# A change to a kernel

A Trainium2 kernel in raw Bass. Each change is traced through the code before it is run; then its result is given, and at the end why.

## The inputs

From the reference program:

~~~python
D_MODEL = 1024
BATCH = 1
SEQ = 512
DEPTH = 2
N_MIXERS = 2
HEAD_DIM = 128
N_MAIN_HEADS = 12
N_MEM_HEADS = 4
N_MEM = 256
INNER = (N_MAIN_HEADS + N_MEM_HEADS) * HEAD_DIM
MAIN_W = N_MAIN_HEADS * HEAD_DIM
MEM_W = N_MEM_HEADS * HEAD_DIM
RET_KEY_DIM = HEAD_DIM // 2
BLOCK_Q = 128
RET_CHUNK = 128
ROPE_BASE = 10000.0
EPS = 1e-6
NEG = -1e30
FOX_IN = 3 * MAIN_W + N_MAIN_HEADS + MEM_W + INNER
RET_IN = 2 * N_MAIN_HEADS * RET_KEY_DIM + MAIN_W + MEM_W + INNER
N_FOX = len(range(0, DEPTH, N_MIXERS))
N_RET = len(range(1, DEPTH, N_MIXERS))
DEPTH_2 = 1
CHUNK = 64
CONV_A_GROUPS = 8
CONV_A_GROUP_DIM = D_MODEL // 16
CONV_A_DIM = CONV_A_GROUPS * CONV_A_GROUP_DIM
CONV_A_WIDTH = 3
DN_HEADS = 4
DN_HEAD_DIM = D_MODEL // 8
DN_DIM = DN_HEADS * DN_HEAD_DIM
DN_CONV_WIDTH = 4
MIX_DIM = CONV_A_DIM + DN_DIM
IN_PROJ_DIM = 3 * CONV_A_DIM + 4 * DN_DIM + 2 * DN_HEADS
N_GROUPS = 4
EXPERTS_PER_GROUP = 8
N_EXPERTS = N_GROUPS * EXPERTS_PER_GROUP
TOP_K = 2
def setup_inputs(seed=0):
    out = dict(first_inputs(seed))
    for name, value in second_inputs(seed + 1).items():
        if name != "x":
            out[name + "_2"] = value
    return out
def setup_inputs(seed=0):
    import zlib
    import numpy as np
    out = dict(_drawn_inputs(seed))
    spreads = {}
    factors = {'mem_norm_g': 6.966}
    for name, (base, spread) in spreads.items():
        noise = np.random.default_rng([zlib.crc32(name.encode()), seed]).standard_normal(out[name].shape)
        drawn = base * np.exp(spread * noise) if base else spread * noise
        out[name] = __import__('jax').numpy.asarray(drawn.astype(out[name].dtype))
    for name, factor in factors.items():
        out[name] = (out[name] * factor).astype(out[name].dtype)
    return out
~~~

## The kernel

This version passes the check below. Parts that the changes do not touch are left out, as marked.

~~~python
import concourse.bass as bass
from concourse import mybir
from contextlib import ExitStack
F32 = mybir.dt.float32
F32R = mybir.dt.float32r
I32 = mybir.dt.int32
ALU = mybir.AluOpType
ACT = mybir.ActivationFunctionType
AX = mybir.AxisListType
P = 128
S = 512
D = 1024
NT = S // P
KD = D // P
NM = 256
# ... lines 16 to 27 left out
N_F, N_BA, N_R, N_END = 0, 12, 20, 56
# ... lines 29 to 52 left out
def make_schedule():
    panels, steps, units = [], [], []
    def panel(kind, n, **meta):
        panels.append(dict(kind=kind, n=n, first=len(steps), **meta))
        for c in range(n):
            steps.append(dict(kind=kind, c=c, n=n, panel=len(panels) - 1, slots=[], **meta))
    for layer in range(2):
# ... lines 60 to 64 left out
        for g in range(8):
            mem = g < 2
            for h in range(2):
                for i in range(NT):
                    kind = "mem" if mem else ("fox", "ret")[layer]
                    w = NM if mem else ((i + 1) * P if layer == 0 else (NT - i) * P)
                    units.append(dict(kind=kind, layer=layer, g=g, h=h, i=i, w=w, mem=mem,
                                      head=16 * layer + 2 * g + h))
# ... lines 73 to 106 left out
    for kind in ("cq", "ck", "cv"):
# ... lines 108 to 110 left out
        for kind in ("ah", "ac", "ab"):
# ... lines 112 to 117 left out
def program(nc, A, out):
    panels, steps, units = make_schedule()
# ... lines 120 to 129 left out
    for un in units:
# ... lines 131 to 169 left out
    with ExitStack() as ctx:
        top = [16512]
        def at(name, shape, dt=F32, offset=None):
            size = 4
            for n in shape[1:]:
                size *= n
            if offset is None:
                offset = top[0]
                top[0] += (size + 31) // 32 * 32
            t = nc.alloc_sbuf_tensor_at(name, shape, dt, offset=offset)
            return t, offset
        cst, _ = at("cst", [P, C_END])
        x, _ = at("x", [P, NT, D])
        gbc, o_gbc = at("gbc", [P, D])
        rope, _ = at("rope", [P, 2, S], offset=o_gbc)
        wn_raw, _ = at("wn_raw", [P, KD, N_END])
        wn_hi, _ = at("wn_hi", [P, KD, N_END], F32R)
        wn_lo, _ = at("wn_lo", [P, KD, N_END], F32R)
        st_, _ = at("stats", [P, 256])
        w_hi, o_w = at("w_hi", [P, SPLIT, PANEL], F32R)
        w_lo, _ = at("w_lo", [P, SPLIT, PANEL], F32R)
        w_raw, _ = at("w_raw", [P, RAW, PANEL])
        hT_hi, o_hT = at("hT_hi", [P, KD, S], F32R)
        hT_lo, _ = at("hT_lo", [P, KD, S], F32R)
        aux, o_aux = at("aux", [P, 2, 2, S])
        gbx, _ = at("gbx", [P, D], offset=o_aux)
        junk, _ = at("junk", [P, D], offset=o_hT + 24576)
        qT, o_q = at("qT", [P, 2, 2, S])
        kT, _ = at("kT", [P, 2, 2, S])
        v, _ = at("v", [P, 2, NT, 256])
        mT_hi, _ = at("mT_hi", [P, KD, NM], F32R, offset=o_q)
        mT_lo, _ = at("mT_lo", [P, KD, NM], F32R, offset=o_q + 4 * KD * NM)
        zs, _ = at("zs", [P, 2, 2, S])
        oT_hi, _ = at("oT_hi", [P, 2, 2, S], F32R)
# ... lines 204 to 209 stand in the diff
        tz, _ = at("tz", [P, S])
        assert top[0] + 2048 <= nc.sbuf_usable_end
        negc, _ = at("negc", [NMAIN, S], offset=top[0])
        xn, _ = at("xn", [P, 2, D], offset=o_s)
        sq, o_sq = at("sq", [P, S], offset=o_s + 4096)
        rt, _ = at("rt", [P, S], offset=top[0])
        gbr = aux[:].rearrange("p a b s -> p (a b) s")
        gq, _ = at("gq", [P, 4, S], offset=o_q)
        gk, _ = at("gk", [P, 4, S], offset=o_q + 8192)
        gv, _ = at("gv", [P, 4, S], offset=o_q + 16384)
        gz, _ = at("gz", [P, 4, S], offset=o_q + 24576)
        ya_hi, _ = at("ya_hi", [P, 4, S], F32R, offset=o_q + 32768)
        ya_lo, _ = at("ya_lo", [P, 4, S], F32R, offset=o_q + 40960)
        o_f = o_q + 49152
        hb, _ = at("hb", [P, 2, S], offset=o_f)
        sg, _ = at("sg", [P, 2, 520], offset=o_f + 4096)
        tz2, _ = at("tz2", [P, S], offset=o_f + 8256)
        sq2, _ = at("sq2", [P, 4, S], offset=o_f + 10304)
        gT, _ = at("gT", [4, S], offset=o_f)
        vn, _ = at("vn", [P, 4, S], offset=o_f)
        kg, _ = at("kg", [P, 4, S], offset=o_f + 8192)
        kd = gv
        dt_, _ = at("dt", [P, S], offset=o_f + 16384)
        dT, _ = at("dT", [P, S], offset=o_f + 18432)
        dt2, _ = at("dt2", [P, S], offset=o_hT + 16384)
# ... lines 235 to 240 stand in the diff
        TT, _ = at("TT", [P, 4, S], offset=o_hT + 8192)
        U, _ = at("U", [P, 4, S], offset=o_hT + 16384)
        LT, _ = at("LT", [P, 4, S], offset=o_hT + 24576)
        nw, iT, ob = T_, LT, gk
        SS, _ = at("SS", [P, 2, S], offset=o_hT + 16384)
        vnw, _ = at("vnw", [P, 2, S], offset=o_hT + 16384 + 4096)
        yb_hi, _ = at("yb_hi", [P, 4, S], F32R, offset=o_hT)
        yb_lo, _ = at("yb_lo", [P, 4, S], F32R, offset=o_hT + 8192)
        vecs = st_[:, 140:140 + V_END]
        rowc = st_[:, 205:205 + R_END]
        m_a, _ = at("m_a", [P, 6, PANEL], offset=o_aux)
        m_b, _ = at("m_b", [P, 8, PANEL], offset=o_w)
        o_m = o_aux + 4 * 6 * PANEL
        xs, _ = at("xs", [P, 2, D], offset=o_m)
        ys, _ = at("ys", [P, 2, S], offset=o_m + 8192)
        th, _ = at("th", [P, 2, 256], offset=o_hT)
        sg_, _ = at("msl", [P, 2, 256], offset=o_hT + 2048)
        mid, _ = at("mid", [P, 2, 256], offset=o_hT + 4096)
        mT, _ = at("mT", [P, 2, 256], offset=o_hT + 6144)
        xT, _ = at("xT", [P, 2, KD, P], offset=o_hT + 8192)
# ... lines 261 to 263 left out
        yg, _ = at("yg", [P, 2 * NT, D], offset=o_aux)
        rb, _ = at("rb", [P, 2048], offset=o_hT + 18432)
        rT_hi, _ = at("rT_hi", [P, KD, S], F32R, offset=o_hT + 16384)
        rT_lo, _ = at("rT_lo", [P, KD, S], F32R, offset=o_w + 49152)
        xn_b, _ = at("xn_b", [P, 2, D], offset=o_f)
        junk_r, _ = at("junk_r", [P, D], offset=o_s + 8192)
# ... lines 270 to 272 left out
        ti, _ = at("ti", [P, NT], I32, offset=oi)
        di, _ = at("di", [P, 8], I32, offset=oi + 32)
        yi, _ = at("yi", [P, 8], I32, offset=oi + 64)
        ix, _ = at("ix", [P, NB], I32, offset=oi + 96)
        ov, _ = at("ov", [P, NOV + 1], I32, offset=oi + 96 + 4 * NB)
        ix2, _ = at("ix2", [P, NPAIR], I32, offset=oi + 96 + 4 * NB + 4 * (NOV + 1))
# ... lines 279 to 310 left out
        PJ = [ctx.enter_context(nc.psum_tensor(f"PJ{i}", [P, D], F32)) for i in range(2)]
        PB = [ctx.enter_context(nc.psum_tensor(f"PB{i}", [P, S], F32)) for i in range(4)]
        PS, PT, PO = PB[0:2], PB[2], PB[3]
        def sem(name):
            return ctx.enter_context(nc.semaphore(name))
# ... lines 316 to 345 left out
        s_ready = sem("s_ready")
        s_read = sem("s_read")
# ... lines 348 to 352 left out
        v_done = sem("v_done")
# ... lines 354 to 358 left out
        ot_done = sem("ot_done")
# ... lines 360 to 372 left out
        g_tr, g_vn, g_kg, g_D, g_dT, g_kk, g_LT, g_bt, g_umm, g_uc, g_tmm, g_tup = [
            sem(n) for n in ("g_tr", "g_vn", "g_kg", "g_D", "g_dT", "g_kk", "g_LT", "g_bt", "g_umm", "g_uc", "g_tmm",
                             "g_tup")]
# ... lines 376 to 379 left out
        nr_mm, nr_sb = sem("nr_mm"), sem("nr_sb")
# ... lines 381 to 384 left out
        (r_mm, r_g, r_e, r_E, r_rk, r_dst, r_ov, r_tab, r_sc, r_ix, r_i2, r_set) = [
            sem(n) for n in ("r_mm", "r_g", "r_e", "r_E", "r_rk", "r_dst", "r_ov", "r_tab", "r_sc",
# ... lines 387 to 391 left out
        c_g = [sem(f"c_g{i}") for i in range(2 * NT)]
        c_x = sem("c_x")
        s_out = sem("s_out")
# ... lines 395 to 400 stand in the diff
            pe.matmul(dst, lh, rh, start=start, stop=False)
            pe.matmul(dst, lh, rl, start=False, stop=False)
            return pe.matmul(dst, ll, rh, start=False, stop=stop)
# ... lines 404 to 417 left out
        def _(sp):
# ... lines 419 to 470 left out
            def load_panel(e, j, n, full):
                one = slice(e, e + 1) if isinstance(e, int) else bass.ds(e, 1)
                sp.dma_start(m_slot(n), A["w_moe"][one, j].rearrange("o p n -> p (o n)")).then_inc(full, 16)
            sp.wait_ge(y_fin, 4)
            sp.wait_ge(mm_done, gdn_step)
            for n, (e, j) in enumerate(PANELS):
# ... lines 477 to 480 left out
                if n == 12:
                    sp.wait_ge(r_mm, 1)
# ... lines 483 to 507 left out
        def _(pool):
            pool.dma_start(gbc[:], A["gains"][2:3, :].broadcast_to([P, D])).then_inc(s_gain, 16)
            for L in range(2):
                if L == 1:
                    pool.wait_ge(ot_done, 16)
                    pool.wait_ge(t_copied, nsoft_of(0))
                    pool.wait_ge(v_done, 64)
# ... lines 515 to 517 left out
                    pool.wait_ge(s_read, 64)
# ... lines 519 to 526 left out
                for g in range(2, 8):
                    if L or g >= 4:
                        pool.wait_ge(s_read, 64 * L + 8 * (g - 1) if g >= 4 else 64 * L)
                    m = 2 * (g - 2)
                    dst = aux[:, g % 2, :, :]
# ... lines 532 to 536 left out
            pool.wait_ge(s_read, NUNIT)
# ... lines 538 to 541 left out
            pool.dma_start(gbr, A["scr_g"].partition_broadcast(P)).then_inc(d_gb, 16)
            n = 0
            pool.wait_ge(n_xn, tiles_before[6])
            for l in range(NLVL):
# ... lines 546 to 556 stand in the diff
            pool.dma_start(gbc[:], A["gains"][4:5, :].broadcast_to([P, D])).then_inc(s_gain, 16)
            pool.iota(ti[:], [[P, NT]], base=0, channel_multiplier=1).then_inc(r_set, 1)
            pool.memset(ix[:], S).then_inc(r_set, 1)
            pool.wait_ge(r_set, 2)
# ... lines 561 to 576 left out
            for par in range(2):
                pool.dma_start(ix[par * CAP:par * CAP + CAP, :],
# ... lines 579 to 608 left out
        def _(act):
# ... lines 610 to 617 left out
            def split_hi(n, j):
# ... lines 619 to 624 left out
                act.activation(w_hi[:, n % SPLIT, j * w:(j + 1) * w], w_raw[:, n % RAW, j * w:(j + 1) * w],
                               ACT.Copy).then_inc(hi_done, 1)
# ... lines 627 to 646 left out
            def norm_hi(n):
                kind, nt = NORMS[n]
                dst = mT_hi if kind == "mem" else hT_hi
                for q in range(2 * nt):
                    t, hf = q // 2, q % 2
                    act.wait_ge(n_tr, 2 * tiles_before[n] + q + 1)
                    act.activation(dst[:, 4 * hf:4 * hf + 4, t * P:(t + 1) * P],
                                   PB[q % 4][:].rearrange("p (a b) -> p a b", a=4), ACT.Copy).then_inc(n_hi, 1)
            def narrow_out(n, w):
                act.wait_ge(nr_mm, n + 1)
                act.activation(nT[0:w, :], PB[1][0:w, :], ACT.Copy).then_inc(nr_sb, 1)
# ... lines 658 to 662 left out
            def forget_out():
                act.wait_ge(f_cum, 1)
                act.activation(negc[:], PB[1][0:NMAIN, :], ACT.Copy, scale=-1.0).then_inc(f_neg, 1)
            def slot(k, layer):
# ... lines 667 to 671 left out
                if in_layer(k - 1, layer) and units[k - 1]["kind"] != "ret":
                    un = units[k - 1]
                    act.wait_ge(t_done, un["soft"] + 1)
                    if k - 1 >= 2:
                        act.wait_ge(v_done, k - 2)
                    act.activation(pT[:, (k - 1) % 2, 0:un["w"]], PT[:, 0:un["w"]], ACT.Copy).then_inc(t_copied, 1)
                if in_layer(k - 2, layer) and units[k - 2]["kind"] == "ret" and units[k - 2]["i"] == NT - 1:
                    un = units[k - 2]
                    act.wait_ge(o_dve, un["head"] + 1)
                    if un["ret"] >= 1:
                        act.wait_ge(og_used, un["ret"])
                    else:
                        act.wait_ge(t_copied, nsoft_of(1))
                        act.wait_ge(v_done, 64 + 16)
                    act.activation(sq[:], PO[:], ACT.Square).then_inc(o_act, 1)
                if in_layer(k - 3, layer) and units[k - 3]["kind"] == "ret" and units[k - 3]["i"] == NT - 1:
                    act.wait_ge(ms_done, units[k - 3]["ret"] + 1)
                    rsqrt(sq[:], PT[:], 1.0 / HD).then_inc(sd_done, 1)
            def evacuate(s):
# ... lines 691 to 695 left out
                if kind in ("cq", "ck", "cv"):
# ... lines 697 to 701 left out
                    act.activation(sg[:, m % 2, 3:3 + S], pj[:, 0:S], ACT.Copy).then_inc(freed_act, 1)
                    return
                if kind == "ah":
                    if st["half"]:
                        act.wait_ge(q_fin, 9 + c)
                    act.activation(hb[:, c, :], pj[:, 0:S], ACT.Copy).then_inc(freed_act, 1)
# ... lines 708 to 713 left out
                if kind == "kmT":
                    act.activation(kmT[:, 2 * st["half"] + c, :], pj[:, 0:NM], ACT.Copy).then_inc(freed_act, 1)
                    return
                if kind == "vm":
                    act.activation(vm[:, c, 256 * st["half"]:256 * st["half"] + 256], pj[:, 0:256],
                                   ACT.Copy).then_inc(freed_act, 1)
# ... lines 720 to 726 left out
                if c == 0 and g >= 2:
                    act.wait_ge(v_done, last_unit(L, g - 2) + 1)
                if kind == "q":
                    act.activation(qT[:, g % 2, c, :], pj[:, 0:S], ACT.Copy).then_inc(freed_act, 1)
                elif kind == "k":
                    act.activation(kT[:, g % 2, c, :], pj[:, 0:S], ACT.Copy).then_inc(freed_act, 1)
                elif kind == "v":
                    act.activation(v[:, g % 2, 2 * c:2 * c + 2, :].rearrange("p a b -> p (a b)"), pj[:, 0:S],
                                   ACT.Copy).then_inc(freed_act, 1)
# ... lines 736 to 772 left out
            def decay_out():
# ... lines 774 to 776 left out
                act.activation(gT[:], PB[1][0:4, :], ACT.Copy).then_inc(d_gT, 1)
# ... lines 778 to 788 left out
            def delta_net():
                act.wait_ge(q_fin, 12)
                for c in range(4):
                    act.wait_ge(g_tr, c + 1)
                    act.activation(vn[:, c, :], PB[c][:], ACT.Copy, scale=0.5).then_inc(g_vn, 1)
# ... lines 794 to 796 left out
                act.wait_ge(g_LT, 4)
                n = 4
                for l in range(1, NLVL):
                    for c in range(4):
                        act.wait_ge(g_umm, n + 1)
                        if n >= 8:
                            act.wait_ge(g_tmm, n - 7)
                        act.activation(U[:, c, :], PB[c][:], ACT.Copy).then_inc(g_uc, 1)
                        n += 1
                for c in range(4):
                    act.wait_ge(g_nmm, c + 1)
                    act.activation(nw[:, c, :], PB[c][:], ACT.Copy).then_inc(g_nw, 1)
# ... lines 809 to 812 left out
                for c in range(4):
                    act.wait_ge(g_omm, c + 1)
                    act.activation(ob[:, :, c * P:(c + 1) * P], PB[1][:].rearrange("p (h n) -> p h n", h=4),
                                   ACT.Copy).then_inc(g_oe, 1)
# ... lines 817 to 825 left out
            def y_high(h):
                act.wait_ge(y_t, h + 1)
                act.activation(yb_hi[:, h, :], gz[:, h, :], ACT.Copy).then_inc(y_sd, 1)
# ... lines 829 to 848 left out
            def router_hi(t):
                for hf in range(2):
                    act.wait_ge(n_tr, 2 * (tiles_before[6] + t) + hf + 1)
                    act.activation(rT_hi[:, 4 * hf:4 * hf + 4, t * P:(t + 1) * P],
                                   PB[2 + hf][:].rearrange("p (a b) -> p a b", a=4), ACT.Copy).then_inc(n_hi, 1)
            for s, st in enumerate(steps):
                L = st["layer"]
                if s == 0 or steps[s - 1]["layer"] != L:
# ... lines 857 to 859 left out
                    if L == 0:
                        act.wait_ge(s_const, 64)
                        act.activation(wn_hi[:], wn_raw[:], ACT.Copy).then_inc(s_wn, 1)
# ... lines 863 to 886 left out
                    stages[L, s - layer_first[L]]()
                if L == 2:
                    silu_and_square(s)
                    roots(s - 1)
# ... lines 891 to 900 stand in the diff
            act.activation(de, de, ACT.Exp).then_inc(r_e, 1)
            def x_copy_act(buf):
                return act.activation(xT[:, buf, 0:4, :].rearrange("p a b -> p (a b)"), PB[0][:], ACT.Copy)
            def tanh_half(i):
                return act.activation(th[:, i, :], PJ[0][:, S * i:S * i + 256], ACT.Tanh, scale=0.5)
            def mT_copy(i):
                return act.activation(mT[:, i, :], PB[2 + i][:, 0:256], ACT.Copy)
            def y_copy(i):
                return act.activation(ys[:, i, :], PJ[1][:, S * i:S * i + S], ACT.Copy)
            def y_store(blk, i, done):
                rows = slice(blk * CAP, blk * CAP + CAP) if isinstance(blk, int) else bass.ds(blk * CAP, CAP)
# ... lines 912 to 957 left out
        def _(dve):
# ... lines 959 to 963 left out
            def split_lo(n, j):
# ... lines 965 to 967 left out
                dve.tensor_tensor(w_lo[:, n % SPLIT, j * w:(j + 1) * w], w_raw[:, n % RAW, j * w:(j + 1) * w],
                                  w_hi[:, n % SPLIT, j * w:(j + 1) * w].bitcast(F32),
                                  ALU.subtract).then_inc(lo_done, 1)
# ... lines 971 to 1004 left out
            def norm_lo(n, t):
                kind, nt = NORMS[n]
                hi, lo = (mT_hi, mT_lo) if kind == "mem" else (hT_hi, hT_lo)
                for hf in range(2):
                    q = 2 * t + hf
                    dve.wait_ge(n_hi, 2 * tiles_before[n] + q + 1)
                    dve.tensor_tensor(lo[:, 4 * hf:4 * hf + 4, t * P:(t + 1) * P],
                                      PB[q % 4][:].rearrange("p (a b) -> p a b", a=4),
                                      hi[:, 4 * hf:4 * hf + 4, t * P:(t + 1) * P].bitcast(F32),
                                      ALU.subtract).then_inc(n_lo, 1)
# ... lines 1015 to 1020 left out
            def forget_log():
                dve.wait_ge(f_ln, 1)
                dve.scalar_tensor_tensor(logf, logf, 0.0, absf, ALU.min, ALU.subtract).then_inc(f_log, 1)
            def soft1(k):
                un = units[k]
                w, b = un["w"], k % 2
                dve.wait_ge(s_ready, k + 1)
                if un["soft"] >= 2:
                    dve.wait_ge(t_done, un["soft"] - 1)
                if un["kind"] == "fox":
                    dve.wait_ge(aux_full[un["g"] % 2], 16 * (un["g"] // 2))
                    ins = dve.scalar_tensor_tensor(sc[:, b, 0:w], PS[b][:, 0:w], QK_SCALE,
                                                   aux[:, un["g"] % 2, un["h"], 0:w], ALU.mult, ALU.add)
                else:
                    ins = dve.tensor_scalar(sc[:, b, 0:w], PS[b][:, 0:w], QK_SCALE, None, ALU.mult)
                ins.then_inc(s_read, 1)
                dve.wait_ge(s_read, k + 1)
                if un["kind"] == "fox":
                    link(dve.tensor_tensor(sc[:, b, w - P:w], sc[:, b, w - P:w], cst[:, C_CM:C_CM + P], ALU.add))
                dve.tensor_reduce(mx[:, b:b + 1], sc[:, b, 0:w], AX.X, ALU.max, negate=True).then_inc(m_ready, 1)
            def soft2(k):
                un = units[k]
                w, b = un["w"], k % 2
                dve.wait_ge(e_done, un["soft"] + 1)
                link(dve.reciprocal(rinv[:, b:b + 1], rsum[:, b:b + 1]))
# ... lines 1046 to 1062 stand in the diff
                if un["kind"] != "ret":
                    split_head(un)
            def split_head(un):
                L, g, h = un["layer"], un["g"], un["h"]
                par = g % 2
                if h == 0 and g >= 2:
                    dve.wait_ge(mm_done, panel_end(o_panel[(L, g - 2)]))
                link(dve.tensor_copy(oT_hi[:, par, h, :], og[:]))
                dve.tensor_tensor(oT_lo[:, par, h, :], og[:], oT_hi[:, par, h, :].bitcast(F32),
                                  ALU.subtract).then_inc(ot_done, 1)
            def ret_scale(k):
                un = units[k]
                dve.wait_ge(sd_done, un["ret"] + 1)
                dve.tensor_tensor(og[:], og[:], sq[:], ALU.mult).then_inc(og_used, 1)
                dve.wait_ge(og_used, un["ret"] + 1)
                split_head(un)
            def slot_first(k, layer):
                if in_layer(k, layer):
                    if units[k]["kind"] == "ret":
# ... lines 1082 to 1084 left out
                if in_layer(k - 2, layer) and units[k - 2]["i"] == NT - 1:
                    gate(k - 2)
            def slot_second(k, layer):
                if in_layer(k, layer) and units[k]["kind"] != "ret":
                    soft2(k)
                if in_layer(k - 3, layer) and units[k - 3]["kind"] == "ret" and units[k - 3]["i"] == NT - 1:
                    ret_scale(k - 3)
            def rotate(s):
# ... lines 1093 to 1099 left out
                dve.tensor_tensor(rt[:], PJ[s % 2][:, S:2 * S], rope[:, 1, :], ALU.mult).then_inc(freed_dve, 1)
# ... lines 1101 to 1154 left out
            def finish_one(r):
# ... lines 1156 to 1161 left out
                else:
# ... lines 1163 to 1166 left out
                    dve.tensor_tensor(ya_lo[:, t, :], y, ya_hi[:, t, :].bitcast(F32), ALU.subtract).then_inc(q_fin, 1)
# ... lines 1168 to 1187 left out
            def decay_ends():
# ... lines 1189 to 1192 left out
                dve.tensor_tensor(edk, gl, gn, ALU.subtract).then_inc(d_e2, 1)
            def heads(t):
                return t.rearrange("p (h n) -> p h n", h=4)
            def per_head(col, c):
                return col[:, 4 * c:4 * c + 4].unsqueeze(2).broadcast_to([P, 4, P])
            def decay_mask(n):
# ... lines 1199 to 1201 left out
                dve.tensor_tensor(heads(dts[n % 2][:]), gbr[:, :, c * P:(c + 1) * P],
                                  cst[:, C_CMT:C_CMT + P].unsqueeze(1).broadcast_to([P, 4, P]),
                                  ALU.add).then_inc(g_D, 1)
            def delta_net():
                dve.wait_ge(d_e, 1)
                link(dve.tensor_scalar(bexp, egn, -1.0, None, ALU.mult))
                for c in range(4):
                    b = PB[c]
                    dve.wait_ge(g_tr, 5 + c)
                    link(dve.tensor_tensor(heads(kg[:, c, :]), heads(b[:]), per_head(bexp, c), ALU.mult))
                    dve.tensor_tensor(heads(kd[:, c, :]), heads(b[:]), per_head(edk, c), ALU.mult).then_inc(g_kg, 1)
                decay_mask(0)
                for c in range(4):
# ... lines 1215 to 1218 left out
                    link(dve.tensor_tensor(LT[:, c, :], PB[c][:], dTs[c % 2][:], ALU.mult))
                    dve.tensor_tensor(heads(LT[:, c, :]), heads(LT[:, c, :]), per_head(beta, c),
                                      ALU.mult).then_inc(g_LT, 1)
# ... lines 1222 to 1228 stand in the diff
                for l in range(1, NLVL):
                    for c in range(4):
                        dve.wait_ge(g_tup, n - 3)
                        dve.wait_ge(g_tmm, n - 3)
                        if l < NLVL - 1:
                            dve.tensor_tensor(T_[:, c, :], T_[:, c, :], PJ[c // 2][:, (c % 2) * S:(c % 2 + 1) * S],
                                              ALU.subtract)
                        dve.tensor_tensor(TT[:, c, :], TT[:, c, :], PB[c][:], ALU.subtract).then_inc(g_tup, 1)
# ... lines 1237 to 1239 left out
                for c in range(4):
# ... lines 1241 to 1244 left out
                    dve.tensor_tensor(iT[:, c, :], PJ[c // 2][:, (c % 2) * S:(c % 2 + 1) * S], dTs[c % 2][:],
# ... lines 1246 to 1249 left out
                for c in range(4):
                    dve.wait_ge(g_vmm, c + 1)
                    dve.tensor_tensor(heads(vnw[:, c % 2, :]), heads(PB[0][:]), per_head(beta, c),
# ... lines 1253 to 1268 left out
            def y_low(h):
                dve.wait_ge(y_sd, Y_HIGH[h])
                dve.tensor_tensor(yb_lo[:, h, :], gz[:, h, :], yb_hi[:, h, :].bitcast(F32),
                                  ALU.subtract).then_inc(y_fin, 1)
# ... lines 1273 to 1293 left out
            def router_lo(t):
                for hf in range(2):
                    dve.wait_ge(n_hi, 2 * (tiles_before[6] + t) + hf + 1)
                    dve.tensor_tensor(rT_lo[:, 4 * hf:4 * hf + 4, t * P:(t + 1) * P],
                                      PB[2 + hf][:].rearrange("p (a b) -> p a b", a=4),
                                      rT_hi[:, 4 * hf:4 * hf + 4, t * P:(t + 1) * P].bitcast(F32),
                                      ALU.subtract).then_inc(n_lo, 1)
# ... lines 1301 to 1306 left out
            for s, st in enumerate(steps):
                L = st["layer"]
                if s == 0 or steps[s - 1]["layer"] != L:
                    norm_scale(2 * L)
                    norm_scale(2 * L + 1)
                    if L == 0:
                        dve.wait_ge(s_wn, 1)
                        dve.tensor_tensor(wn_lo[:], wn_raw[:], wn_hi[:].bitcast(F32), ALU.subtract).then_inc(s_wn, 1)
# ... lines 1315 to 1367 left out
            dve.wait_ge(r_mm, 1)
# ... lines 1369 to 1371 left out
            dve.tensor_tensor(F["gs"], Lg, wide(gmx, NG), ALU.subtract).then_inc(r_g, 1)
# ... lines 1373 to 1382 left out
            dve.tensor_tensor(de, m1, m0, ALU.subtract).then_inc(r_g, 1)
# ... lines 1384 to 1440 left out
            for par in range(2):
                rows = slice(par * CAP, par * CAP + CAP)
                dve.tensor_copy(ix2[rows, :], ix[rows, par:NE:2]).then_inc(r_i2, 1)
# ... lines 1444 to 1486 left out
        def _(pe):
# ... lines 1488 to 1499 left out
            def narrow(n, c0, w):
# ... lines 1501 to 1503 left out
                last.then_inc(nr_mm, 1)
            def narrow_transpose(n, w):
                pe.wait_ge(nr_sb, n + 1)
# ... lines 1507 to 1517 left out
            def products(s, middle):
# ... lines 1519 to 1541 left out
                elif kind == "v":
                    wh, wl = w_view(n, KD)
                    for a in range(2):
                        t = 2 * c + a
                        for k in range(KD):
                            last = mm3(pe, pj[:, 256 * a:256 * a + 256],
                                       (hT_hi[:, k, t * P:(t + 1) * P], hT_lo[:, k, t * P:(t + 1) * P]),
                                       (wh[:, k, :], wl[:, k, :]), k == 0, k == KD - 1)
                elif kind == "o2":
                    wh, wl = w_view(n, 2)
                    k0 = 2 * (st["g"] % 2)
# ... lines 1553 to 1558 left out
                    for hf in range(2):
                        for k in range(2):
                            last = mm3(pe, pj[:, hf * S:(hf + 1) * S],
                                       (lh[:, k0 + k, c * P:(c + 1) * P], ll[:, k0 + k, c * P:(c + 1) * P]),
                                       (wh[:, k, hf * S:(hf + 1) * S], wl[:, k, hf * S:(hf + 1) * S]),
                                       k == 0, k == 1)
                elif kind == "o":
                    wh, wl = w_view(n, 2)
                    par = st["g"] % 2
                    if c == 0:
                        pe.wait_ge(ot_done, 16 * st["layer"] + 2 * (st["g"] + 1))
                    for hf in range(2):
                        for k in range(2):
                            last = mm3(pe, pj[:, hf * S:(hf + 1) * S],
                                       (oT_hi[:, par, k, c * P:(c + 1) * P], oT_lo[:, par, k, c * P:(c + 1) * P]),
                                       (wh[:, k, hf * S:(hf + 1) * S], wl[:, k, hf * S:(hf + 1) * S]),
                                       k == 0, k == 1)
                last.then_inc(mm_done, 1)
# ... lines 1577 to 1582 stand in the diff
                                 and st.get("g") == un["g"] and st["kind"] in ("q", "k", "v", "rqk")] + [0])
                        if c:
# ... lines 1585 to 1591 stand in the diff
                qs = slice(i * P, (i + 1) * P)
                if un["kind"] == "fox":
                    last = pe.matmul(PS[b][:, 0:w], qT[:, par, h, qs], kT[:, par, h, 0:w], start=True, stop=True)
# ... lines 1595 to 1602 stand in the diff
                pe.wait_ge(p_ready, un["soft"] + 1)
                if un["soft"] >= 1:
                    pe.wait_ge(t_copied, un["soft"])
                for a in range(un["w"] // P):
                    last = pe.transpose(PT[:, a * P:(a + 1) * P], sc[:, k % 2, a * P:(a + 1) * P], ident)
                last.then_inc(t_done, 1)
            def values(k):
                un = units[k]
                par, h, i, w = un["g"] % 2, un["h"], un["i"], un["w"]
                hs = slice(h * P, (h + 1) * P)
                if i == 0:
                    if un["head"] >= 1:
                        pe.wait_ge(o_dve, un["head"])
# ... lines 1616 to 1623 stand in the diff
                    for a in range(w // P):
                        lhs = (vm[:, a, (2 * un["g"] + h) * P:(2 * un["g"] + h + 1) * P] if un["mem"]
                               else v[:, par, a, hs])
                        last = pe.matmul(PO[:, i * P:(i + 1) * P], lhs, pT[:, k % 2, a * P:(a + 1) * P],
                                         start=(a == 0), stop=(a == w // P - 1))
                last.then_inc(v_done, 1)
            def slot(k, layer):
# ... lines 1631 to 1634 left out
                if in_layer(k - 1, layer) and units[k - 1]["kind"] != "ret":
                    transposes(k - 1)
                if in_layer(k - 3, layer) and units[k - 3]["kind"] == "ret" and units[k - 3]["i"] == NT - 1:
                    pe.wait_ge(o_act, units[k - 3]["ret"] + 1)
                    if units[k - 3]["ret"] >= 1:
                        pe.wait_ge(sd_done, units[k - 3]["ret"])
# ... lines 1641 to 1650 left out
            def sums(s):
                if s in norm_steps:
# ... lines 1653 to 1657 left out
                    pe.matmul(PJ[s % 2][:, S:2 * S], cst[:, c0:c0 + P], sq2[:, r % 4, :],
                              start=True, stop=True).then_inc(q_sum, 1)
            def delta_net():
                H4 = [slice(h * P, (h + 1) * P) for h in range(4)]
                pe.wait_ge(q_fin, 12)
                for a, src in enumerate((gv, gk)):
                    for c in range(4):
                        if a:
                            pe.wait_ge(g_vn, c + 1)
                        for h in range(4):
                            last = pe.transpose(PB[c][:, H4[h]], src[:, h, c * P:(c + 1) * P], ident)
                        last.then_inc(g_tr, 1)
                for c in range(4):
                    cs = slice(c * P, (c + 1) * P)
                    pe.wait_ge(g_kg, c + 1)
                    for h in range(4):
                        last = pe.matmul(PB[c][:, H4[h]], gk[:, h, cs], gk[:, h, cs], start=True, stop=True)
                    last.then_inc(g_kk, 1)
                n = 0
                for l in range(NLVL):
                    for c in range(4):
                        pe.wait_ge(g_bt, n + 1)
                        if l:
# ... lines 1681 to 1689 stand in the diff
                    if l == 0:
                        continue
                    n -= 4
                    for c in range(4):
                        pe.wait_ge(g_uc, n - 3)
                        if l < NLVL - 1:
                            for h in range(4):
                                pe.matmul(PJ[c // 2][:, (c % 2) * S + h * P:(c % 2) * S + (h + 1) * P],
                                          TT[:, c, H4[h]], U[:, c, H4[h]], start=True, stop=True)
                        for h in range(4):
                            last = pe.matmul(PB[c][:, H4[h]], U[:, c, H4[h]], TT[:, c, H4[h]], start=True, stop=True)
                        last.then_inc(g_tmm, 1)
                        n += 1
                for c in range(4):
                    pe.wait_ge(g_tup, 4 * NLVL + c - 3)
                    for h in range(4):
                        last = pe.matmul(PB[c][:, H4[h]], kg[:, c, H4[h]], TT[:, c, H4[h]], start=True, stop=True)
                    last.then_inc(g_nmm, 1)
                for c in range(4):
                    cs = slice(c * P, (c + 1) * P)
                    for h in range(4):
                        last = pe.matmul(PJ[c // 2][:, (c % 2) * S + h * P:(c % 2) * S + (h + 1) * P],
                                         gk[:, h, cs], gq[:, h, cs], start=True, stop=True)
                    last.then_inc(g_imm, 1)
                for c in range(4):
                    cs = slice(c * P, (c + 1) * P)
# ... lines 1716 to 1726 left out
                    if c < 3:
                        for h in range(4):
                            last = pe.matmul(PB[2][:, H4[h]], kd[:, c, H4[h]], vnw[:, c % 2, H4[h]],
# ... lines 1730 to 1735 left out
                    for h in range(4):
                        if c:
                            pe.matmul(PB[1][:, H4[h]], SS[:, c % 2, H4[h]], gq[:, h, cs], start=True, stop=False)
                        last = pe.matmul(PB[1][:, H4[h]], vnw[:, c % 2, H4[h]], iT[:, c, H4[h]],
# ... lines 1740 to 1745 left out
            def router_transpose(t):
                pe.wait_ge(n_xn, tiles_before[6] + t + 1)
                for hf in range(2):
                    if t:
                        pe.wait_ge(n_lo, 2 * (tiles_before[6] + t - 1) + hf + 1)
                    for a in range(4):
                        k = 4 * hf + a
# ... lines 1753 to 1764 stand in the diff
                if s == 0 or steps[s - 1]["layer"] != L:
                    norm_transpose(2 * L)
                    norm_transpose(2 * L + 1)
# ... lines 1768 to 1786 left out
                if s >= 1 and steps[s - 1]["kind"] == "rqk":
                    pe.wait_ge(rr_ready, rope_no(s - 1) + 1)
                    pe.matmul(PJ[(s - 1) % 2][:, S:2 * S], cst[:, C_PERM:C_PERM + P],
                              (qT, kT)[steps[s - 1]["c"]][:, steps[s - 1]["g"] % 2, 1, :],
# ... lines 1791 to 1793 left out
                if L == 2:
                    sums(s - 1)
                    if s == gdn_step:
                        y_sums()
                    if s == last_o2 + 2:
                        router_transpose(0)
# ... lines 1800 to 1809 stand in the diff
            pe.matmul(PB[1][:, 0:NT * NE], cst[:, C_STRI:C_STRI + P], E4.rearrange("p t n -> p (t n)"),
                      start=True, stop=False)
            pe.matmul(PB[1][:, NT * NE:(NT + 1) * NE], ones, E4[:, 0, :], start=False, stop=False)
            for j in range(NT):
# ... lines 1814 to 1819 left out
            def pair_transpose(buf):
                for k in range(KD):
                    last = pe.transpose(PB[k // 4][:, (k % 4) * P:(k % 4 + 1) * P], xs[:, buf, k * P:(k + 1) * P],
                                        ident)
                return last
            def gate_up_panel(j, n, i, buf, half):
                w = m_slot(n)
                for kk in range(2):
                    k = 2 * j + kk
                    for c in range(2):
                        last = pe.matmul(PJ[0][c * CAP:(c + 1) * CAP, S * i:S * i + S],
                                         xT[:, buf, k, half * CAP:(half + 1) * CAP],
                                         w[:, kk * D + c * S:kk * D + (c + 1) * S], start=(k == 0), stop=(k == KD - 1))
                return last
            def hidden_transpose(i):
                for c in range(2):
                    last = pe.transpose(PB[2 + i][:, c * P:(c + 1) * P], mid[:, i, c * P:(c + 1) * P], ident)
# ... lines 1837 to 1968 left out
~~~

## The check

Each version is built for the chip and then run in the instruction-level simulator with its race detector on. The run must end, and the outputs must be finite and agree with the reference within bounds. A version can fail by a data race, a semaphore race, a deadlock, NaN or inf, wrong values, a read of memory that it has not written, or a refusal by the build. The simulator fills memory that was never written with NaN and refuses most reads of bytes that still belong to an earlier tile.

## Change 1, to the kernel above

~~~diff
--- before.py
+++ after.py
@@ -204,6 +204,8 @@
         oT_lo, _ = at("oT_lo", [P, 2, 2, S], F32R)
         kmT, _ = at("kmT", [P, NMEM, NM])
         vm, _ = at("vm", [P, 2, MEM_W])
+        sc1, _ = at("sc1", [P, 4 * NM], offset=top[0] - 8192)
+        sc1_b, _ = at("sc1_b", [P, NM], offset=top[0] - 4096)
         sc, o_s = at("sc", [P, 2, S])
         pT, _ = at("pT", [P, 2, S])
         og, _ = at("og", [P, S])
@@ -235,6 +237,9 @@
         dT2, _ = at("dT2", [P, S], offset=o_hT + 18432)
         dts, dTs = (dt_, dt2), (dT, dT2)
         bt, _ = at("bt", [P, 2, S], offset=o_gbc)
+        bt2, _ = at("bt2", [P, 2, S], offset=o_f + 16384)
+        def bt_(n):
+            return (bt, bt2)[n % 4 // 2][:, n % 2, :]
         gs, _ = at("gs", [P, 512], offset=top[0])
         nT, _ = at("nT", [36, S], offset=top[0])
         T_, _ = at("T", [P, 4, S], offset=o_hT)
@@ -395,6 +400,14 @@
         s_x1 = sem("s_x1")
         a_ch = sem("a_ch")
         v_ch = sem("v_ch")
+        def ret_first(k):
+            return k - 4 * units[k]["h"] - units[k]["i"]
+        def ret_sc(k):
+            un = units[k]
+            i, w = un["i"], un["w"]
+            if un["h"] == 0:
+                return sc[:, i % 2, 0:w]
+            return (sc1[:, 0:S], sc1[:, S:S + w], sc1_b[:], sc1[:, S + 3 * P:S + 4 * P])[i]
         ident = cst[:, C_ID:C_ID + P]
         def mm3(pe, dst, lhs, rhs, start, stop):
             (lh, ll), (rh, rl) = lhs, rhs
@@ -546,11 +559,13 @@
                 m = cst[:, C_LVL + l * P:C_LVL + (l + 1) * P].unsqueeze(1).broadcast_to([P, 4, P])
                 for c in range(4):
                     pool.wait_ge(g_LT, c + 1)
-                    if n >= 2:
-                        pool.wait_ge(g_umm, n - 1)
-                    if 2 <= n < 6:
-                        pool.wait_ge(g_tup, n - 1)
-                    pool.tensor_tensor(bt[:, n % 2, :].rearrange("p (h n) -> p h n", h=4),
+                    if n == 2:
+                        pool.wait_ge(g_LT, 4)
+                    if n >= 4:
+                        pool.wait_ge(g_umm, n - 3)
+                    if 4 <= n < 8:
+                        pool.wait_ge(g_tup, n - 3)
+                    pool.tensor_tensor(bt_(n).rearrange("p (h n) -> p h n", h=4),
                                        LT[:, c, :].rearrange("p (h n) -> p h n", h=4), m, ALU.mult).then_inc(g_bt, 1)
                     n += 1
             pool.wait_ge(g_umm, 4 * NLVL)
@@ -891,10 +906,16 @@
                     y_stage(s - gdn_step)
             router_squares(0)
             router_squares(1)
+            def router_logits_out(t):
+                ts = slice(t * P, (t + 1) * P)
+                act.wait_ge(nr_mm, 3 + t)
+                act.activation(nT[0:36, ts], (PB[1], PJ[0])[t % 2][0:36, ts], ACT.Copy).then_inc(nr_sb, 1)
             for t in range(NT):
                 router_hi(t)
                 if t + 2 < NT:
                     router_squares(t + 2)
+            for t in range(NT):
+                router_logits_out(t)
             act.wait_ge(r_g, 1)
             act.activation(fld["ge"], fld["gs"], ACT.Exp).then_inc(r_e, 1)
             act.wait_ge(r_g, 2)
@@ -1046,17 +1067,23 @@
                 dve.tensor_scalar(sc[:, b, 0:w], sc[:, b, 0:w], rinv[:, b:b + 1], None, ALU.mult).then_inc(p_ready, 1)
             def decay(k):
                 un = units[k]
-                w, b, g = un["w"], k % 2, un["g"]
-                dve.wait_ge(s_ready, k + 1)
+                w, g, i = un["w"], un["g"], un["i"]
+                if un["h"]:
+                    return
+                k0 = ret_first(k)
                 dve.wait_ge(aux_full[g % 2], 48 + 16 * (g // 2))
-                dve.wait_ge(v_done, k - 1)
-                dve.tensor_tensor(sc[:, b, 0:w], PS[b][:, 0:w], aux[:, g % 2, un["h"], 0:w],
-                                  ALU.mult).then_inc(s_read, 1)
+                dve.wait_ge(v_done, k0 + i - 1)
+                for h in range(2):
+                    dve.wait_ge(s_ready, k0 + 2 * i + h + 1)
+                    dve.tensor_tensor(ret_sc(k + 4 * h), PS[h][:, 0:w], aux[:, g % 2, h, 0:w],
+                                      ALU.mult).then_inc(s_read, 1)
             def gate(k):
                 un = units[k]
                 L, g, h = un["layer"], un["g"], un["h"]
                 par = g % 2
                 dve.wait_ge(v_done, k + 1)
+                if un["head"]:
+                    dve.wait_ge(ot_done, un["head"])
                 last = dve.scalar_tensor_tensor(og[:], PO[:], 0.5, zs[:, par, h, :], ALU.mult, ALU.mult)
                 last.then_inc(o_dve, 1)
                 dve.wait_ge(o_dve, un["head"] + 1)
@@ -1222,7 +1249,7 @@
                 for c in range(4):
                     dve.wait_ge(g_bt, c + 1)
                     one = ident.unsqueeze(1).broadcast_to([P, 4, P])
-                    dve.tensor_tensor(heads(TT[:, c, :]), one, heads(bt[:, c % 2, :]), ALU.subtract)
+                    dve.tensor_tensor(heads(TT[:, c, :]), one, heads(bt_(c)), ALU.subtract)
                     dve.wait_ge(g_umm, c + 1)
                     dve.tensor_tensor(heads(T_[:, c, :]), one, heads(PB[c][:]), ALU.subtract).then_inc(g_tup, 1)
                 n = 4
@@ -1577,6 +1604,8 @@
             def scores(k):
                 un = units[k]
                 par, h, i, w, b = un["g"] % 2, un["h"], un["i"], un["w"], k % 2
+                if un["kind"] == "ret" and h:
+                    return
                 if h == 0 and i == 0:
                     for who in ("act", "dve"):
                         c = max([st["freed"][1] for st in steps if st["freed"][0] == who and st["layer"] == un["layer"]
@@ -1585,7 +1614,9 @@
                             pe.wait_ge(freed[who], c)
                     if un["kind"] == "ret":
                         pe.wait_ge(rot_done, 2 * (un["g"] - 1))
-                if k >= 2:
+                if un["kind"] == "ret":
+                    pe.wait_ge(s_read, ret_first(k) + 2 * i)
+                elif k >= 2:
                     pe.wait_ge(s_read, k - 1)
                 if k == 1:
                     pe.wait_ge(f_neg, 1)
@@ -1595,8 +1626,11 @@
                 elif un["kind"] == "mem":
                     last = pe.matmul(PS[b][:, 0:w], qT[:, par, h, qs], kmT[:, 2 * un["g"] + h, :], start=True, stop=True)
                 else:
-                    hp = slice(64 * h, 64 * h + 64)
-                    last = pe.matmul(PS[b][:, 0:w], kT[hp, par, 0, qs], qT[hp, par, 0, i * P:S], start=True, stop=True)
+                    for h in range(2):
+                        hp = slice(64 * h, 64 * h + 64)
+                        pe.matmul(PS[h][:, 0:w], kT[hp, par, 0, qs], qT[hp, par, 0, i * P:S],
+                                  start=True, stop=True).then_inc(s_ready, 1)
+                    return
                 last.then_inc(s_ready, 1)
             def transposes(k):
                 un = units[k]
@@ -1616,8 +1650,8 @@
                     if un["kind"] == "ret" and un["ret"] >= 1:
                         pe.wait_ge(o_act, un["ret"])
                 if un["kind"] == "ret":
-                    pe.wait_ge(s_read, k + 1)
-                    last = pe.matmul(PO[:, i * P:S], v[:, par, i, hs], sc[:, k % 2, 0:w],
+                    pe.wait_ge(s_read, ret_first(k) + 2 * i + h + 1)
+                    last = pe.matmul(PO[:, i * P:S], v[:, par, i, hs], ret_sc(k),
                                      start=(i == 0), stop=(i == NT - 1))
                 else:
                     pe.wait_ge(t_copied, un["soft"] + 1)
@@ -1681,9 +1715,9 @@
                             pe.wait_ge(g_tup, n - 3)
                         for h in range(4):
                             if l == 0:
-                                last = pe.transpose(PB[c][:, H4[h]], bt[:, n % 2, H4[h]], ident)
+                                last = pe.transpose(PB[c][:, H4[h]], bt_(n)[:, H4[h]], ident)
                             else:
-                                last = pe.matmul(PB[c][:, H4[h]], bt[:, n % 2, H4[h]], T_[:, c, H4[h]],
+                                last = pe.matmul(PB[c][:, H4[h]], bt_(n)[:, H4[h]], T_[:, c, H4[h]],
                                                  start=True, stop=True)
                         last.then_inc(g_umm, 1)
                         n += 1
@@ -1753,12 +1787,15 @@
                         last = pe.transpose(PB[2 + hf][:, a * P:(a + 1) * P], xn_r(t)[:, k * P:(k + 1) * P], ident)
                     last.then_inc(n_tr, 1)
             def router_logits(t):
+                ts = slice(t * P, (t + 1) * P)
                 pe.wait_ge(n_lo, 2 * (tiles_before[6] + t + 1))
                 for k in range(KD):
-                    last = mm3(pe, PB[0][:, 36 * t:36 * t + 36],
-                               (rT_hi[:, k, t * P:(t + 1) * P], rT_lo[:, k, t * P:(t + 1) * P]),
-                               (wn_hi[:, k, N_R:N_R + 36], wn_lo[:, k, N_R:N_R + 36]), k == 0, k == KD - 1)
-                return last
+                    last = mm3(pe, (PB[1], PJ[0])[t % 2][0:36, ts], (wn_hi[:, k, N_R:N_R + 36], wn_lo[:, k, N_R:N_R + 36]),
+                               (rT_hi[:, k, ts], rT_lo[:, k, ts]), k == 0, k == KD - 1)
+                last.then_inc(nr_mm, 1)
+            def router_columns(t):
+                pe.wait_ge(nr_sb, 3 + t)
+                return pe.transpose(PB[0][:, 36 * t:36 * t + 36], nT[0:36, t * P:(t + 1) * P], ident[0:36, 0:36])
             pe.wait_ge(s_cst, 16)
             for s, st in enumerate(steps):
                 L = st["layer"]
@@ -1800,10 +1837,14 @@
             router_transpose(1)
             router_transpose(2)
             router_logits(0)
+            router_transpose(3)
             router_logits(1)
-            router_transpose(3)
+            router_columns(0)
             router_logits(2)
-            router_logits(3).then_inc(r_mm, 1)
+            router_columns(1)
+            router_logits(3)
+            router_columns(2)
+            router_columns(3).then_inc(r_mm, 1)
             pe.wait_ge(r_E, 1)
             ones = cst[:, C_ONE:C_ONE + P]
             E4 = fld["E"]
~~~

### Trace

1. The diff, hunk by hunk.
 - `sc1` and `sc1_b` are laid at `top[0] - 8192` and `top[0] - 4096`.
 - `bt2` goes at `o_f + 16384`, and `bt_(n)` cycles four slots.
 - `ret_first` and `ret_sc` index retention buffers.
 - Pool: waits on `g_LT`, `g_umm` and `g_tup` for four slots.
 - ACT: `router_logits_out` copies PB[1]/PJ[0] to `nT`, raising `nr_sb`.
 - DVE: `decay` handles both heads at h=0, and `gate` waits `ot_done`.
 - DVE and PE: `bt_` replaces `bt`.
 - PE: `scores` writes PS[0] and PS[1] as a pair, and `values` reads `ret_sc`.
 - PE: router logits are formed transposed, then turned by `router_columns` into PB[0]; `router_transpose(3)` moves up.

2. Placement of `sc1`. `kmT` is indexed `2 * g + h` for g<2, so four blocks of 256 fp32 make 4096 bytes; `vm` is 2·512·4 = 4096. At that point `top[0]-8192` is therefore the start of `kmT` and `top[0]-4096` the start of `vm`. `sc1` takes 4096 bytes and `sc1_b` 1024. The widths are 512, 384, 256, 128 for i=0..3. The slices of `sc1` are 0:512, 512:896 and 896:1024, with i=2 in `sc1_b`. They are disjoint and exact, and no space is added.

3. Can `sc1` overwrite live memory keys or values? The first retention unit is 80. `decay(80)` waits `v_done` 79 and `s_ready` 81. The latter follows `scores(80)`, after `scores(79)`, the last `kmT` reader. The Trainium skill's TensorE page says matmuls complete in program order, so `kmT` is dead. `vm` is last read by values(79); `sc1_b` is written at i=2 after `v_done` 81. Closed.

4. Reuse in later groups. At pair i, units through `k0+i-2` are finished. For h=0, `sc[i % 2]` was last read by unit k0+i-2 at i=2 and 3, and by unit k0+i-6 at i=0 and 1 of a later group. At i=0 and 1 of the first group, units 78 and 79 occupied those slots, and the waits are 79 and 80. For h=1 the previous group's readers are k0-4, k0-3, k0-2 and k0-1, against waits covering k0-2, k0-1, k0 and k0+1. Each is covered.

5. Counts. Pair i raises `s_ready` and `s_read` to k0+2i+1 and k0+2i+2. With k0=80: 81/82, 83/84, 85/86, 87/88, so the group ends at k0+8. `scores` waits `s_read` at k0+2i before rewriting PS[0] and PS[1]; at i=0 that is 80, meaning unit 79 was read. `values` for h=1, i=3 waits k0+8. Pool waits for aux reuse at multiples of eight, when both heads of the old group have been read. No count is ambiguous.

6. Does the pairing deadlock? PE scores for pair i+1 need DVE's pair i. Pair i needs `v_done` k0+i-1, the same number as the old `v_done, k - 1`. The placement of `values` in `slot` is left out, but the unchanged threshold at h=0 adds no new dependence there. The h=1 slots issue neither scores nor decay, removing waits. `gate` waits `ot_done` at the head number: `ret_scale` of the previous head runs at its last unit plus 3, and the next gate at plus 6, both on DVE. No cycle appears.

7. The PS pair uses K=64 at partitions 0 and 64, hence different row tiles. The Trainium skill's PSUM page forbids different row tiles writing one bank together. PS[0] and PS[1] are separate 2 KiB tensors, and DVE reads each only after its own increment. `rot_done` and `freed` were already waited before the group. Closed.

8. After layer 1, `hb` and `sg` lie over `kmT` and `vm`. ACT's writes of them come from layer 2 products, which PE issues after layer 1's values, so `sc1` is dead before those writes.

9. `bt2` occupies o_f+16384 to 20480, which is `dt_` and `dT`. At n=2 Pool waits `g_LT` 4, so DVE has read all four first-pass masks. No Pool product is needed to form `LT`, so that wait does not cycle. At n=4 the wait is `g_umm` 1 and `g_tup` 1: PE and DVE have finished slot 0. At n=7 both are 4. At n=8, `g_umm` 5 covers n=4; DVE reads `bt_` only at level 0. The last n follows the same formula.

10. Are `dt_` and `dT` recreated for `iT` before `bt2` dies, or expected to survive it? Four chunks share two buffers, so the second pass must refill them, and ACT's later phase sits after `g_nw`. Those refill lines are left out. DVE's final level waits for the last `g_tmm`, after every `bt2` matmul, so a refill after the loop is ordered. The printed lines show no earlier one.

11. Router matmul: lhsT is `wn_hi[:, k, 36 columns]`, rhs 128 tokens, so output is [36,128] fp32. The three split products are preserved. `PJ[0]` slices stay below column 512, one bank. The transpose from [36,128] to [128,36] uses `ident[0:36, 0:36]`, legal.

12. Bank order: logits(0) PB[1], transpose(3), logits(1) PJ[0], columns(0), logits(2) PB[1], columns(1), logits(3) PJ[0]. columns(0) waits `nr_sb` 3, so ACT left PB[1] before logits(2). columns(1) waits 4, protecting PJ[0]. PJ[0]'s old output reader is covered by `router_transpose(3)`, which needs the normalized last tile and hence its completed residual. Later PB[1] use follows columns(2) and its `nr_sb` 5. No collision.

13. Could PE and ACT cross-wait? ACT does all four `router_hi` before `router_logits_out`. router_hi(3) needs transpose(3), issued before PE's first `nr_sb` wait. transpose(3) needs router_lo(2), hence ACT's third copy. The chain moves. `narrow` has two weight sections before `N_R`, so 3+t continues its counters.

14. `nT` reuses `top[0]` and is written before each column transpose reads it. The old `negc` and `rt` uses, and the delta-net uses of `gs`, are earlier. `oi` and the router fields have left-out offsets; a live table at `top[0]` cannot be excluded, but no printed line shows one.

15. The forecast is a pass. The riskiest new access is `sc1` over `kmT` and `vm`, closed by `dve.wait_ge(v_done, k0 + i - 1)` with the pair's `s_ready` wait. What remains is the unseen address of the tables and the mask refill.

Verdict before the run: it passes the check (chance of passing: 82 in 100).

### Result

The version passed the check.

## Why change 1 passed

A near version failed with a data race:

~~~text
PsumBankConflict: PSUM bank conflict (core 0): Activation READ(PB1) and the earlier PE WRITE(PB1) both use PSUM bank 5, partitions 0-31, and nothing orders them: the earlier instruction is PE instruction #6288 and engine Activation is only synchronized with PE instructions through #6267.
Prior Instruction I-14547 :  PE Matmult out=[dt.float32@PB1_set+128:[[512, 36], [1, 128]]] in=[dt.float32r@rT_hi_125_set+3200:[[4096, 128], [1, 128]], dt.float32r@wn_lo_55_set+356:[[448, 128], [1, 36]]] start_tensor_calc=False stop_tensor_calc=False tile_size=(128, 64) tile_position=(0, 0) 
[cut]
~~~

From that version to this one:

~~~diff
--- before.py
+++ after.py
@@ -910,5 +910,5 @@
                 ts = slice(t * P, (t + 1) * P)
                 act.wait_ge(nr_mm, 3 + t)
-                act.activation(nT[0:36, ts], PB[1][0:36, ts], ACT.Copy).then_inc(nr_sb, 1)
+                act.activation(nT[0:36, ts], (PB[1], PJ[0])[t % 2][0:36, ts], ACT.Copy).then_inc(nr_sb, 1)
             for t in range(NT):
                 router_hi(t)
@@ -1791,9 +1791,9 @@
                 pe.wait_ge(n_lo, 2 * (tiles_before[6] + t + 1))
                 for k in range(KD):
-                    last = mm3(pe, PB[1][0:36, ts], (wn_hi[:, k, N_R:N_R + 36], wn_lo[:, k, N_R:N_R + 36]),
+                    last = mm3(pe, (PB[1], PJ[0])[t % 2][0:36, ts], (wn_hi[:, k, N_R:N_R + 36], wn_lo[:, k, N_R:N_R + 36]),
                                (rT_hi[:, k, ts], rT_lo[:, k, ts]), k == 0, k == KD - 1)
                 last.then_inc(nr_mm, 1)
             def router_columns(t):
-                pe.wait_ge(nr_sb, 2 + t)
+                pe.wait_ge(nr_sb, 3 + t)
                 return pe.transpose(PB[0][:, 36 * t:36 * t + 36], nT[0:36, t * P:(t + 1) * P], ident[0:36, 0:36])
             pe.wait_ge(s_cst, 16)
~~~

The place most easily broken is the router's transposed logits. PE forms chunk t while ACT copies an earlier chunk to `nT`. The copy's own wait is `act.wait_ge(nr_mm, 3 + t)`, and neither it nor the earlier `router_hi` waits order anything against PE's next chunk.

The passing version writes `(PB[1], PJ[0])[t % 2][0:36, ts]`, so `router_logits(1)` uses another bank than the copy of chunk 0. Before `router_logits(2)` returns to PB[1], `router_columns(0)` does `pe.wait_ge(nr_sb, 3 + t)`, value 3: the copy of chunk 0 is done. `router_columns(1)` waits 4 and guards PJ[0] likewise.

The near version put every chunk in PB[1]. Its message names PE #6288 writing `PB1_set+128`, which is chunk 1. Operand offsets 3200 = 6·512+128 and 356 = 6·56+20 give k = 6. That is the third product of k = 6, number 21 of the chunk, so #6267 stands just before the chunk. The ACT read is likely the copy of chunk 0; its columns differ, but the bank is the same.

The rule comes from the message and the Trainium skill's PSUM page: two engines on one bank and quadrant need an order, whatever the columns. The near `nr_sb, 2 + t` was also one short: with two earlier narrow copies, 2 was already met, so it held back neither `router_logits(2)` nor the read of `nT`. That second fault alone was not run.

The trace in hindsight. The forecast was right. Step 12 decided it: the alternation of PB[1] and PJ[0], with `nr_sb` 3 before `router_logits(2)` and 4 before `router_logits(3)`, is exactly what the near version lacked. Recounts hold: retention pairs 81/82 to 87/88, `sc1` slices to 1024, Pool's `n == 8` waiting `g_umm` 5.

The two earlier narrow sections in step 13 rest partly on left-out lines. So do the refill of `dt_` and `dT` in step 10, the old PJ[0] reader in step 12, and the tables at `oi` in step 14. The simulator pass settles these doubts for the checker, not for a chip.

To carry over. When a matmul is split into chunks that another engine copies out while the next chunk is formed, check order per PSUM bank, not per column slice, and recount the copy semaphore's starting value from its earlier uses before trusting the wait that lets a bank be reused.
